# Two decoder layers: causal attention and retention, each followed by an MLP

A Trainium2 kernel in raw Bass, and a series of changes to it. Each change is traced through the code, then its result is given.

The sync engine streams 112 weight chunks through a ring of four `raw` slots; ACT and DVE split each chunk into `hi` and `lo`, and PE forms three products per operand pair into the `acc` banks. Activations are normalised by transposing `x` into `scr` banks, from which ACT writes `hT_hi` and DVE writes `hT_lo`. During the QKV and first output chunks, PE, ACT and DVE each walk the same `SCHEDULE` of slots, which places rotary, score, softmax and attend steps behind the weight matmuls. The engines run independent streams, and counted semaphores such as `qkT_ready`, `m_ready`, `pT_ready`, `o_ready` and `oT_ready` order every reuse of a `scr` bank or shared buffer.

## The inputs

The reference program's inputs, by name, type and shape:

~~~text
x: float32 [1, 256, 1024]
norm_mix_g: float32 [2, 1024]
norm_mlp_g: float32 [2, 1024]
a_w_qkv: float32 [1, 1024, 3072]
a_q_gain: float32 [1, 128]
a_k_gain: float32 [1, 128]
a_w_o: float32 [1, 1024, 1024]
r_w_in: float32 [1, 1024, 6144]
r_w_out: float32 [1, 2048, 1024]
mlp_w1: float32 [2, 1024, 4096]
mlp_w2: float32 [2, 4096, 1024]
~~~

## The kernel

This version passes the check below. Parts that the changes do not touch are left out, as marked.

~~~python
from contextlib import ExitStack, contextmanager
import numpy as np
import concourse.bass as bass
from concourse import mybir
F32 = mybir.dt.float32
F32R = mybir.dt.float32r
BF16 = mybir.dt.bfloat16
ACT = mybir.ActivationFunctionType
ALU = mybir.AluOpType
AX = mybir.AxisListType.X
P = 128
SEQ = 256
D = 1024
FF = 4096
TT = SEQ // P
KD = D // P
KF = FF // P
HA = 8
HR = 4
DK = D // HR
DV = 2 * D // HR
THETA = 10000.0
EPS = 1e-6
NEG = -1e30
RING = 4
AHEAD = RING - 1
CH = 2048
NC = 512
MC = 256
C_QKV = 0
C_WO = C_QKV + 12
C_W1 = [C_WO + 4, 80]
C_W2 = [C_W1[0] + 16, 96]
C_QK = C_W2[0] + 16
C_VG = C_QK + 8
C_WOUT = C_VG + 16
CHUNKS = 112
B_QKV = 0
B_WO = 12
B_W1 = [16, 64]
B_W2 = [32, 80]
B_QK = 36
B_VG = 44
B_WOUT = 60
TOK_WO = 6
TOK_VG = 10
TOK_WOUT = 18
TOK_W2 = [8, 20]
GAIN = [0, 2, 1, 3]
WO_ORDER = [(0, 0), (1, 0), (0, 1), (1, 1)]
WOUT_ORDER = [(0, 0), (0, 1), (0, 2), (1, 0), (1, 1), (1, 2), (0, 3), (1, 3)]
QKV_ORDER = [0, 2, 1, 3, 4, 5]
SLOTS = 4 * 6 + 4
def attention_schedule():
    at = [[] for _ in range(SLOTS)]
    for k in range(0, SLOTS, 2):
        at[k].append(("split", k // 2 + AHEAD))
    for b in range(4):
        for t in range(TT):
            p = 2 * b + t
            at[4 * b + 3 + t].append(("raw", p))
            at[4 * b + 4 + t].append(("rope", p))
            at[4 * b + 6 + t].append(("T", p))
    for i in range(4):
        at[4 * (4 + i // 2) + 3 + i % 2].append(("v", i))
    for h, (sc, tr, av) in enumerate([(12, 16, 20), (13, 17, 21), (14, 18, 22), (16, 19, 23),
                                      (20, 22, 24), (21, 23, 25), (22, 24, 26), (23, 25, 27)]):
        at[sc].append(("S", h))
        at[sc].append(("E", h))
        at[sc + 1].append(("N", h))
        at[tr].append(("P", h))
        at[av].append(("A", h))
    for k in range(20, SLOTS):
        h = k - 20
        if h >= 1:
            at[k].insert(0, ("O", h - 1))
    at[SLOTS - 1].append(("O", HA - 1))
    return at
SCHEDULE = attention_schedule()
class Ticks:
    def __init__(self, sem):
        self.sem, self.n, self.shift = sem, 0, 0
    def mark(self, instruction):
        instruction.then_inc(self.sem, 1)
        self.n += 1
        return self.n + self.shift
    def now(self):
        return self.n + self.shift
def program(nc, x_in, tables, norm_mix_g, norm_mlp_g, a_w_qkv, a_q_gain, a_k_gain, a_w_o, r_w_in,
            r_w_out, mlp_w1, mlp_w2, out):
    rope_a, rope_r, decay, causal, ident_in = tables
    with ExitStack() as ctx:
        def sb(name, shape, dt=F32):
            return ctx.enter_context(nc.sbuf_tensor(name, shape, dt))
        def sem(name):
            return ctx.enter_context(nc.semaphore(name))
        raw = sb("raw", [P, RING, CH])
        hi = sb("hi", [P, RING, CH], F32R)
        lo = sb("lo", [P, RING, CH], F32R)
        x = sb("x", [P, TT, D])
        hT_hi = sb("hT_hi", [P, KD, SEQ], F32R)
        hT_lo = sb("hT_lo", [P, KD, SEQ], F32R)
        stage_a = sb("stage_a", [P, 2, 512])
        stage_b = sb("stage_b", [P, 2, 512])
        decay_sb = sb("decay_sb", [P, HR, 384])
        pT = nc.alloc_sbuf_tensor_at("pT", [P, 4, 384], F32, offset=nc.sbuf_base - HR * 384 * 4)
        gain_rows = sb("gain_rows", [4 * KD, P])
        rope_r_sb = sb("rope_r_sb", [P, 2, 2, SEQ])
        sT = sb("sT", [P, 384])
        ident = sb("ident", [P, P])
        gcol = sb("gcol", [P, 4, KD])
        junk = sb("junk", [P, 512], BF16)
        ssq = sb("ssq", [P, TT, 2])
        nrm = sb("nrm", [P, 8, TT])
        half = sb("half", [P, 8])
        small = sb("small", [P, 64])
        sb("arena", [P, 2 * KF * SEQ])
        arena_at = nc.sbuf_base - 2 * KF * SEQ * 4
        def at(name, offset, shape, dt=F32):
            return nc.alloc_sbuf_tensor_at(name, shape, dt, offset=arena_at + offset)
        KB = 1024
        aT_hi = at("aT_hi", 0, [P, KF, SEQ], F32R)
        aT_lo = at("aT_lo", 32 * KB, [P, KF, SEQ], F32R)
        qkT = at("qkT", 0, [P, 2, HA, SEQ])
        v_att = at("v_att", 16 * KB, [P, TT, D])
        oT_hi = at("oT_hi", 24 * KB, [P, HA, SEQ], F32R)
        oT_lo = at("oT_lo", 32 * KB, [P, HA, SEQ], F32R)
        q_raw = at("q_raw", 40 * KB, [P, 2, 512])
# ... lines 129 to 140 left out
        acc = ctx.enter_context(nc.psum_tensor("acc", [P, 4, 512], F32))
        scr = ctx.enter_context(nc.psum_tensor("scr", [P, 4, 512], F32))
# ... lines 143 to 197 left out
        def token_chunks(w):
            return w.rearrange("(kg kt p) (n c) -> n kg p kt c", kt=4, p=P, c=NC)
        def feature_chunks(w):
            return w.rearrange("(kt p) (m c) -> m p kt c", p=P, c=MC)
# ... lines 202 to 205 left out
        def tok_view(ring, s):
            return ring[:, s, :].rearrange("p (kt c) -> p kt c", c=NC)
        def feat_view(ring, s):
            return ring[:, s, :].rearrange("p (kt c) -> p kt c", c=MC)
        block = ctx.enter_context(nc.Block())
        @block.sync
        def _(sp):
            def load(g, s, view, src):
                sp.wait_ge(lo_ready, 4 * g + (s + 1))
                sp.dma_start(view(raw, s), src).then_inc(raw_ready[s], 16)
            def load_w1(layer):
                with sp.Fori(0, 4) as i:
                    for s in range(RING):
                        load(i + C_W1[layer] // 4, s, feat_view, w1_w[layer][i * 4 + s])
            def load_w2(layer):
                with sp.Fori(0, 2) as n:
                    for kg in range(8):
                        load(n * 2 + (C_W2[layer] // 4 + kg // 4), kg % 4, tok_view,
                             w2_w[layer][n, kg])
            xv = x_in[0].rearrange("(t p) d -> p t d", p=P)
            def load_qkv(c):
                load(c // 4, c % 4, tok_view, qkv_w[QKV_ORDER[c // 2], c % 2])
# ... lines 228 to 255 left out
        def _(pool):
# ... lines 257 to 272 left out
            def power(dst, src, n):
                nonlocal npow
                npow += 1
                pool.wait_ge(var_ready, npow)
                nc.gpsimd.tensor_tensor(dst, src, half[:, 0:n], ALU.pow).then_inc(pow_ready, 1)
            def norm_power():
                power(nrm[:, 1, :], nrm[:, 0, :], TT)
            norm_power()
            pool.wait_ge(pl.sem, pl.now())
            for p_i in range(8):
# ... lines 283 to 294 left out
                power(small[:, 8 + 4 * (p_i % 2):12 + 4 * (p_i % 2)],
                      small[:, 4 * (p_i % 2):4 * (p_i % 2) + 4], 4)
            pool.wait_ge(oT_ready, HA)
            pool.dma_start(decay_sb[:], decay).then_inc(tables_r_in, 16)
            def mlp(layer):
                norm_power()
                with pool.Fori(0, 4) as i:
                    for s in range(4):
                        c = i * 4 + (16 * layer + s)
                        pool.wait_ge(relu_done, c + 1)
                        pool.wait_ge(aT_ready, c + 1)
                        nc.gpsimd.tensor_tensor(stage_b[:, s % 2, :], stage_a[:, s % 2, :],
                                                stage_a[:, s % 2, :], ALU.mult).then_inc(sq_ready, 1)
# ... lines 308 to 317 left out
            for h in range(HR):
                power(small[:, 20:22], small[:, 18:20], TT)
            mlp(1)
        @block.tensor
        def _(pe):
            pe.sem_inc(used, RING)
            def chunk_in(g, s):
                pe.wait_ge(lo_ready, 4 * g + (s + 1 + RING))
            def three(dst, a_hi, a_lo, b_hi, b_lo, first, last):
                nc.tensor.matmul(dst, a_hi, b_hi, start=first, stop=False)
                nc.tensor.matmul(dst, a_hi, b_lo, start=False, stop=False)
                return nc.tensor.matmul(dst, a_lo, b_hi, start=False, stop=last)
            def token_chunk(c_g, s, first, last, k0, bank0, slot, lhs, after=lambda t: None):
                chunk_in(c_g, s)
                for t in range(TT):
                    if first:
                        pe.wait_ge(acc_free, bank0 + (t + 1))
                    for kt in range(4):
                        k = k0 + kt
                        m = three(acc[:, slot + t, :],
                                  lhs[0][:, k, t * P:(t + 1) * P], lhs[1][:, k, t * P:(t + 1) * P],
                                  tok_view(hi, s)[:, kt, :], tok_view(lo, s)[:, kt, :],
                                  first and kt == 0, last and kt == 3)
                    if t == 0 and last:
                        m.then_inc(tok0_ready, 1)
                    if t == 1:
                        m.then_inc(used, 1)
                    after(t)
            def token_form(g0, s0, n_chunks, bank0, slot, lhs, before=lambda kg: None,
                           between=lambda kg: None):
                for kg in range(n_chunks):
                    before(kg)
                    token_chunk(g0 + (s0 + kg) // RING, (s0 + kg) % RING, kg == 0,
                                kg == n_chunks - 1, 4 * kg, bank0, slot, lhs)
                    between(kg)
            def feature_form(g, s, bank0, hT_need=None):
                chunk_in(g, s)
                pe.wait_ge(acc_free, bank0 + 1)
                for o in range(2):
                    for kt in range(KD):
                        if hT_need is not None and o == 0:
                            pe.wait_ge(hT_ready, hT_need + kt + 1)
                        m = three(acc[:, s, o * SEQ:(o + 1) * SEQ],
                                  feat_view(hi, s)[:, kt, o * P:(o + 1) * P],
                                  feat_view(lo, s)[:, kt, o * P:(o + 1) * P],
                                  hT_hi[:, kt, :], hT_lo[:, kt, :], kt == 0, kt == KD - 1)
                m.then_inc(used, 1)
            def transpose_x(norm, kts):
                for kt in kts:
                    pe.wait_ge(hT_ready, 8 * norm + kt + 1)
                    for t in range(TT):
                        if norm > 0:
                            pe.wait_ge(x_ready, 4 * (norm - 1) + 2 * (kt // 4) + t + 1)
                        m = nc.tensor.transpose(scr[:, kt % 4, t * P:(t + 1) * P],
                                                x[:, t, kt * P:(kt + 1) * P], ident[:])
                    m.then_inc(xT_ready, 1)
            def early_x(norm):
                return lambda kg: transpose_x(norm, range(4)) if kg == 0 else None
            hT = (hT_hi, hT_lo)
            pe.wait_ge(ident_in_sem, 16)
            pe.wait_ge(gains_in, 32)
            nc.tensor.transpose(acc[:, 0, 0:4 * KD], gain_rows[:],
                                ident[0:4 * KD, 0:4 * KD]).then_inc(gainsT_ready, 1)
            for n in range(2):
                pe.wait_ge(x_in_ready[n], 16)
                transpose_x(0, range(4 * n, 4 * n + 4))
            def transpose_rot(p_i):
                pe.wait_ge(rot_ready, p_i + 1)
                if p_i >= 1:
                    pe.wait_ge(qkT_ready, p_i)
                for h in range(4):
                    m = nc.tensor.transpose(scr[:, 0, h * P:(h + 1) * P],
                                            rot[:, p_i % 2, h * P:(h + 1) * P], ident[:])
                m.then_inc(rotT_ready, 1)
            def scores(h):
                pe.wait_ge(qkT_ready, 4 + 4 * (h // 4))
                if h >= 1:
                    pe.wait_ge(m_ready, h)
                nc.tensor.matmul(scr[:, 2, 0:P], qkT[:, 0, h, 0:P], qkT[:, 1, h, 0:P],
                                 start=True, stop=True)
                nc.tensor.matmul(scr[:, 2, P:384], qkT[:, 0, h, P:SEQ], qkT[:, 1, h, :],
                                 start=True, stop=True).then_inc(s_ready, 1)
            def transpose_p(h):
                pe.wait_ge(p_ready, h + 1)
                if h >= 1:
                    pe.wait_ge(pT_ready, h)
                b = scr[:, 1, :]
                p = probs[:, h % 3, :]
                nc.tensor.transpose(b[:, 0:P], p[:, 0:P], ident[:])
                nc.tensor.transpose(b[:, P:2 * P], p[:, P:2 * P], ident[:])
                nc.tensor.transpose(b[:, 2 * P:384], p[:, 2 * P:384], ident[:]).then_inc(pTp_ready, 1)
            def attend(h):
                pe.wait_ge(v_ready, 2 + 2 * (h // 4))
                pe.wait_ge(pT_ready, h + 1)
                if h >= 1:
                    pe.wait_ge(oT_ready, h)
                nc.tensor.matmul(scr[:, 3, 0:SEQ], v_att[:, 0, h * P:(h + 1) * P], pT[:, h % 4, 0:SEQ],
                                 start=True, stop=False)
                nc.tensor.matmul(scr[:, 3, P:SEQ], v_att[:, 1, h * P:(h + 1) * P],
                                 pT[:, h % 4, SEQ:384], start=False, stop=True).then_inc(o_ready, 1)
            def behind(k):
                for what, i in SCHEDULE[k]:
                    if what == "T":
                        transpose_rot(i)
                    elif what == "S":
                        scores(i)
                    elif what == "P":
                        transpose_p(i)
                    elif what == "A":
                        attend(i)
            pe.wait_ge(hT_ready, 4 + 8)
            for c in range(12):
                token_chunk(c // 4, c % 4, c % 2 == 0, c % 2 == 1, 4 * (c % 2), B_QKV + c // 2 * 2,
                            c // 2 * 2 % 4, hT, after=lambda t: behind(2 * c + t))
            oT = (oT_hi, oT_lo)
            for s, (n, kg) in enumerate(WO_ORDER):
                pe.wait_ge(oT_ready, 4 * kg + 4)
                token_chunk(C_WO // 4, s, kg == 0, kg == 1, 4 * kg, B_WO + 2 * n, 2 * n, oT,
                            after=lambda t: behind(24 + 2 * s + t) if s < 2 else
                            transpose_x(1, range(4)) if s == 3 and t == 0 else None)
            transpose_x(1, range(4, KD))
            def mlp(layer, norm):
                feature_form(C_W1[layer] // 4, 0, B_W1[layer], hT_need=4 + 8 * norm)
                for s in range(1, 4):
                    feature_form(C_W1[layer] // 4, s, B_W1[layer] + s)
                with pe.Fori(1, 4) as i:
                    for s in range(4):
                        feature_form(i + C_W1[layer] // 4, s, i * 4 + (B_W1[layer] + s))
                for n in range(2):
                    token_form(C_W2[layer] // 4 + 2 * n, 0, 8, B_W2[layer] + 2 * n, 2 * n,
                               (aT_hi, aT_lo),
                               before=(lambda kg: pe.wait_ge(aT_ready, 2 + 16 * layer + 2 * kg + 2))
                               if n == 0 else (lambda kg: None),
                               between=early_x(norm + 1) if n == 1 and layer == 0 else (lambda kg: None))
            mlp(0, 1)
            transpose_x(2, range(4, KD))
# ... lines 454 to 458 left out
            def z_transposes(h, t):
                pe.wait_ge(z_ready, h * 2 + (t + 1))
                pe.wait_ge(zT_ready, h * 2 + (t + 1))
                for a in range(4):
                    m = nc.tensor.transpose(scr[:, 3, a * P:(a + 1) * P],
                                            sg[:, t, a * P:(a + 1) * P], ident[:])
                m.then_inc(zTp_ready, 1)
            def head(h, first):
                token_form(h + C_VG // 4, 0, 2, h * 4 + B_VG, 0, hT)
                pe.wait_ge(k_cur_ready, h + 1)
                if not first:
                    pe.wait_ge(sT_ready, h)
                for half_d in range(2):
                    nc.tensor.matmul(scr[:, 0, 0:SEQ], k_cur[:, half_d, 0:P],
                                     qk_r[:, bass.ds(h, 1), half_d, :].rearrange("p a t -> p (a t)"),
                                     start=half_d == 0, stop=half_d == 1)
                for half_d in range(2):
                    m = nc.tensor.matmul(scr[:, 0, SEQ:384], k_cur[:, half_d, P:SEQ],
                                         qk_r[:, bass.ds(h, 1), half_d, P:SEQ].rearrange("p a t -> p (a t)"),
                                         start=half_d == 0, stop=half_d == 1)
                m.then_inc(sr_ready, 1)
                if not first:
                    z_transposes(h - 1, 0)
                token_form(h + C_VG // 4, 2, 2, h * 4 + (B_VG + 2), 2, hT,
                           between=lambda kg: z_transposes(h - 1, 1) if not first and kg == 0 else None)
                pe.wait_ge(sT_ready, h + 1)
                pe.wait_ge(v_r_ready, h * 2 + 2)
                nc.tensor.matmul(scr[:, 1, :], sT[:, 0:P], v_r[:, 0, :],
                                 start=True, stop=True).then_inc(y_ready, 1)
                nc.tensor.matmul(scr[:, 2, :], sT[:, P:SEQ], v_r[:, 0, :], start=True, stop=False)
                nc.tensor.matmul(scr[:, 2, :], sT[:, SEQ:384], v_r[:, 1, :],
                                 start=False, stop=True).then_inc(y_ready, 1)
            head(0, True)
            with pe.Fori(1, HR) as h:
                head(h, False)
            for c, (n, kg) in enumerate(WOUT_ORDER):
                pe.wait_ge(zT_ready, 1 + 2 * (kg + 1))
                token_chunk(C_WOUT // 4 + c // 4, c % 4, kg == 0, kg == 3, 4 * kg, B_WOUT + 2 * n,
                            2 * n, (zT_hi, zT_lo),
                            after=lambda t: z_transposes(HR - 1, c - 1) if c in (1, 2) and t == 1 else
                            transpose_x(3, range(4)) if c == 7 and t == 0 else None)
            transpose_x(3, range(4, KD))
            mlp(1, 3)
        @block.scalar
        def _(act):
            def split(g, s):
                act.wait_ge(raw_ready[s], g * 16 + 16)
                act.wait_ge(used, 4 * g + (s + 1))
                nc.scalar.activation(hi[:, s, :], raw[:, s, :], ACT.Copy).then_inc(hi_ready, 1)
            def split_ahead(g, s):
                split(g + (s + AHEAD) // RING, (s + AHEAD) % RING)
            def norm_hi(norm, kts):
                for kt in kts:
                    act.wait_ge(xT_ready, 8 * norm + kt + 1)
                    nc.scalar.activation(hT_hi[:, kt, :], scr[:, kt % 4, 0:SEQ], ACT.Copy,
                                         scale=gcol[:, GAIN[norm], kt:kt + 1]).then_inc(hT_hi_ready, 1)
            def norm_squares(norm):
                for t in range(TT):
                    for n in range(2):
                        if norm + t + n > 0:
                            act.wait_ge(ssq_ready, 4 * norm + 2 * t + n)
                        nc.scalar.activation(junk[:], x[:, t, n * NC:(n + 1) * NC], ACT.Square,
                                             accum_out=ssq[:, t, n:n + 1]).then_inc(ssq_ready, 1)
            act.dma_start(ident[:], ident_in).then_inc(ident_in_sem, 16)
            for i, g in enumerate((norm_mix_g, norm_mlp_g)):
                act.dma_start(gain_rows[i * 2 * KD:(i + 1) * 2 * KD, :],
                              g.rearrange("l (kt p) -> (l kt) p", p=P)).then_inc(gains_in, 16)
            act.wait_ge(gainsT_ready, 1)
            nc.scalar.copy(gcol[:].rearrange("p a b -> p (a b)"), acc[:, 0, 0:4 * KD]).then_inc(gcol_ready, 1)
            split(0, 0)
            act.wait_ge(gcol_ready, 1)
            norm_hi(0, range(KD))
            split(0, 1)
            norm_squares(0)
            split(0, 2)
            def raw_copy(p_i):
                j, t = p_i // 2, p_i % 2
                if t == 0:
                    act.wait_ge(tok0_ready, j + 1)
                else:
                    act.wait_ge(used, 2 * j + 2 + RING)
                bank = acc[:, p_i % 4, :]
                if p_i >= 2:
                    act.wait_ge(rot_ready, p_i - 1)
                nc.scalar.copy(q_raw[:, p_i % 2, :], bank).then_inc(raw_qk, 1)
                nc.scalar.activation(stage_a[:, p_i % 2, :], bank, ACT.Square).then_inc(raw_qk, 1)
            def v_copy(i):
                j, t = 4 + i // 2, i % 2
                if t == 0:
                    act.wait_ge(tok0_ready, j + 1)
                else:
                    act.wait_ge(used, 2 * j + 2 + RING)
                if i == 0:
                    act.wait_ge(r_ready, 1)
                nc.scalar.activation(v_att[:, t, i // 2 * 512:(i // 2 + 1) * 512], acc[:, i, :], ACT.Copy,
                                     scale=nrm[:, 1, t:t + 1]).then_inc(v_ready, 1)
            def store_qkT(p_i):
                j, t = p_i // 2, p_i % 2
                act.wait_ge(rotT_ready, p_i + 1)
                nc.scalar.copy(qkT[:, j % 2, 4 * (j // 2):4 * (j // 2) + 4, t * P:(t + 1) * P],
                               scr[:, 0, :].rearrange("p (h t) -> p h t", t=P)
                               ).then_inc(qkT_ready, 1)
            def exponentials(h):
                act.wait_ge(m_ready, h + 1)
                for t, (a, b) in enumerate(((0, P), (P, 384))):
                    nc.scalar.activation(probs[:, h % 3, a:b], probs[:, h % 3, a:b], ACT.Exp,
                                         bias=small[:, 48 + 2 * (h % 4) + t:49 + 2 * (h % 4) + t],
                                         scale=small[:, 24 + 8 * t + h:25 + 8 * t + h],
                                         accum_out=small[:, 56 + 2 * (h % 4) + t:57 + 2 * (h % 4) + t]
                                         ).then_inc(e_ready, 1)
            def store_pT(h):
                act.wait_ge(pTp_ready, h + 1)
                if h >= 4:
                    act.wait_ge(o_ready, h - 3)
                nc.scalar.copy(pT[:, h % 4, :], scr[:, 1, 0:384]).then_inc(pT_ready, 1)
            def head_hi(h):
                act.wait_ge(o_ready, h + 1)
                nc.scalar.activation(oT_hi[:, h, :], scr[:, 3, 0:SEQ], ACT.Copy).then_inc(oT_hi_ready, 1)
            for k in range(SLOTS):
                for what, i in SCHEDULE[k]:
                    if what == "split":
                        split(i // 4, i % 4)
                    elif what == "raw":
                        raw_copy(i)
                    elif what == "T":
                        store_qkT(i)
                    elif what == "v":
                        v_copy(i)
                    elif what == "E":
                        exponentials(i)
                    elif what == "P":
                        store_pT(i)
                    elif what == "O":
                        head_hi(i)
            for s in range(2, 4):
                split_ahead(C_WO // 4, s)
            norm_hi(1, range(KD))
            def mlp(layer, norm):
                act.wait_ge(x_ready, 4 * norm)
                norm_squares(norm)
                with act.Fori(0, 4) as i:
                    for s in range(4):
# ... lines 601 to 606 left out
                for n in range(2):
                    for kg in range(8):
                        if layer == 0 or n == 0 or kg < 8 - AHEAD:
                            split_ahead(C_W2[layer] // 4 + 2 * n + kg // 4, kg % 4)
                        if layer == 0 and n == 1 and kg == 2:
                            norm_hi(norm + 1, range(4))
            mlp(0, 1)
            norm_hi(2, range(4, KD))
# ... lines 615 to 618 left out
            def store_zT(h, t):
                act.wait_ge(zTp_ready, h * 2 + (t + 1))
                nc.scalar.activation(zT_hi[:, bass.ds(h * 4, 4), t * P:(t + 1) * P],
                                     scr[:, 3, :].rearrange("p (a t) -> p a t", t=P),
                                     ACT.Copy).then_inc(zT_hi_ready, 1)
            def head(h, first):
                act.wait_ge(qk_r_ready, h * 2 + 14)
# ... lines 626 to 631 left out
                for t in range(TT):
# ... lines 633 to 638 left out
                    nc.scalar.activation(v_r[:, t, :], acc[:, t, :], ACT.Copy,
                                         scale=nrm[:, 2, t:t + 1]).then_inc(v_r_ready, 1)
                if not first:
                    store_zT(h - 1, 0)
                split_ahead(h + C_VG // 4, 2)
                if not first:
                    store_zT(h - 1, 1)
                split_ahead(h + C_VG // 4, 3)
                for t in range(TT):
                    if t == 0:
                        act.wait_ge(tok0_ready, h * 2 + (TOK_VG + 2))
                    else:
                        act.wait_ge(used, h * 4 + (C_VG + 4 + RING))
                    nc.scalar.activation(sg[:, t, :], acc[:, 2 + t, :], ACT.Silu,
                                         scale=nrm[:, 1, t:t + 1]).then_inc(sg_ready, 1)
                for t in range(TT):
                    act.wait_ge(y_ready, h * 2 + (t + 1))
                    if t == 1:
                        act.wait_ge(yss_ready, h * 2 + 1)
                    elif not first:
                        act.wait_ge(z_ready, h * 2)
                    nc.scalar.activation(junk[:], scr[:, 1 + t, :], ACT.Square,
                                         accum_out=small[:, 16 + t:17 + t]).then_inc(yss_ready, 1)
            act.wait_ge(r_ready, 3)
# ... lines 663 to 670 left out
            mlp(1, 3)
        @block.vector
        def _(dve):
            dve.sem_inc(lo_ready, RING)
            dve.sem_inc(hT_ready, 4)
            dve.sem_inc(acc_free, 4)
            dve.sem_inc(aT_ready, 2)
            dve.sem_inc(zT_ready, 1)
            def split(g, s):
                dve.wait_ge(hi_ready, 4 * g + (s + 1))
                nc.vector.tensor_tensor(lo[:, s, :], raw[:, s, :], hi[:, s, :].bitcast(F32),
                                        ALU.subtract).then_inc(lo_ready, 1)
            def split_ahead(g, s):
                split(g + (s + AHEAD) // RING, (s + AHEAD) % RING)
            def norm_lo(norm, kts):
                for kt in kts:
                    dve.wait_ge(hT_hi_ready, 8 * norm + kt + 1)
                    nc.vector.scalar_tensor_tensor(hT_lo[:, kt, :], scr[:, kt % 4, 0:SEQ],
                                                   gcol[:, GAIN[norm], kt:kt + 1],
                                                   hT_hi[:, kt, :].bitcast(F32), ALU.mult,
                                                   ALU.subtract).then_inc(hT_ready, 1)
            def own(instruction):
                dve.wait_ge(dv.sem, dv.mark(instruction))
            npow = 0
            def power_done():
                nonlocal npow
                npow += 1
                dve.wait_ge(pow_ready, npow)
            def norm_factors(norm):
                dve.wait_ge(ssq_ready, 4 * norm + 4)
                own(nc.vector.tensor_tensor(nrm[:, 0, :], ssq[:, :, 0], ssq[:, :, 1], ALU.add))
                nc.vector.tensor_scalar(nrm[:, 0, :], nrm[:, 0, :], 1.0 / D, EPS, ALU.mult,
                                        ALU.add).then_inc(var_ready, 1)
                power_done()
                own(nc.vector.tensor_tensor(nrm[:, 2, :], nrm[:, 1, :], nrm[:, 1, :], ALU.mult))
                own(nc.vector.tensor_scalar(nrm[:, 3, :], nrm[:, 2, :], 1.0 / P, None, ALU.mult))
                nc.vector.tensor_scalar(nrm[:, 4, :], nrm[:, 2, :], 1.0 / DV, None,
                                        ALU.mult).then_inc(r_ready, 1)
                dve.wait_ge(r_ready, norm + 1)
            split(0, 0)
            norm_lo(0, range(KD))
            split(0, 1)
            norm_factors(0)
            split(0, 2)
            def head_variance(p_i):
                t = p_i % 2
                ss = small[:, 4 * (p_i % 2):4 * (p_i % 2) + 4]
                dve.wait_ge(raw_qk, 2 * p_i + 2)
                dve.sem_inc(acc_free, 1)
                own(nc.vector.reduce_sum(ss, stage_a[:, p_i % 2, :].rearrange("p (h d) -> p h d", d=P),
                                         axis=AX))
                nc.vector.tensor_scalar(ss, ss, nrm[:, 3, t:t + 1], EPS, ALU.mult,
                                        ALU.add).then_inc(var_ready, 1)
            def rope(p_i):
                j, t = p_i // 2, p_i % 2
                u4 = stage_b[:, p_i % 2, :].rearrange("p (h d) -> p h d", d=P)
# ... lines 727 to 739 left out
                else:
                    own(nc.vector.tensor_scalar(pw, pw, nrm[:, 1, t:t + 1], None, ALU.mult))
                    nc.vector.tensor_tensor(r4, r4, pw.unsqueeze(2).broadcast_to([P, 4, P]),
                                            ALU.mult).then_inc(rot_ready, 1)
            def v_left(i):
                dve.wait_ge(v_ready, i + 1)
                dve.sem_inc(acc_free, 1)
            def masked(h):
# ... lines 748 to 750 left out
                mx = small[:, 40 + 2 * (h % 4):42 + 2 * (h % 4)]
                for t, (a, b) in enumerate(((0, P), (P, 384))):
                    dv.mark(nc.vector.tensor_tensor_reduce(
                        out=probs[:, h % 3, a:b], in0=scr[:, 2, a:b], in1=mask[:, a:b], scale=1.0,
                        scalar=-3e38, op0=ALU.add, op1=ALU.max, accum_out=mx[:, t:t + 1]))
                dve.wait_ge(dv.sem, dv.now())
                fq = small[:, 24:40].rearrange("p (t h) -> p t h", t=2)[:, :, h]
                nc.vector.scalar_tensor_tensor(small[:, 48 + 2 * (h % 4):50 + 2 * (h % 4)], mx, -1.0, fq,
                                               ALU.mult, ALU.mult).then_inc(m_ready, 1)
            def normalised(h):
                dve.wait_ge(e_ready, 2 * h + 2)
                rs = small[:, 56 + 2 * (h % 4):58 + 2 * (h % 4)]
                own(nc.vector.reciprocal(rs, rs))
                for t, (a, b) in enumerate(((0, P), (P, 384))):
                    i = nc.vector.tensor_scalar(probs[:, h % 3, a:b], probs[:, h % 3, a:b],
                                                rs[:, t:t + 1], None, ALU.mult)
                i.then_inc(p_ready, 1)
            def head_lo(h):
                dve.wait_ge(oT_hi_ready, h + 1)
                nc.vector.tensor_tensor(oT_lo[:, h, :], scr[:, 3, 0:SEQ], oT_hi[:, h, :].bitcast(F32),
                                        ALU.subtract).then_inc(oT_ready, 1)
            for k in range(SLOTS):
                for what, i in SCHEDULE[k]:
                    if what == "split":
                        split(i // 4, i % 4)
                    elif what == "raw":
                        head_variance(i)
                    elif what == "rope":
                        rope(i)
                    elif what == "v":
                        v_left(i)
                    elif what == "S":
                        masked(i)
                    elif what == "N":
                        normalised(i)
                    elif what == "O":
                        head_lo(i)
            def update_x(stage, n, c_last, slot, n_tok, scale=None, tiles=range(TT)):
                for t in tiles:
                    if t == 0:
# ... lines 791 to 793 left out
                    xs = x[:, t, n * NC:(n + 1) * NC]
                    if scale is None:
                        i = nc.vector.tensor_tensor(xs, acc[:, slot + t, :], xs, ALU.add)
                    else:
# ... lines 798 to 808 left out
            norm_lo(1, range(4, KD))
            def mlp(layer, norm):
                norm_factors(norm)
                with dve.Fori(0, 4) as i:
                    for s in range(4):
# ... lines 814 to 851 left out
            def z_lo(h, t):
                dve.wait_ge(zT_hi_ready, h * 2 + (t + 1))
                k = bass.ds(h * 4, 4)
                nc.vector.tensor_tensor(zT_lo[:, k, t * P:(t + 1) * P],
                                        scr[:, 3, :].rearrange("p (a t) -> p a t", t=P),
                                        zT_hi[:, k, t * P:(t + 1) * P].bitcast(F32),
                                        ALU.subtract).then_inc(zT_ready, 1)
# ... lines 859 to 884 left out
            def own_r(instruction, h, k):
                instruction.then_inc(dv.sem, 1)
                dve.wait_ge(dv.sem, h * 2 + (dv.n + k + 1))
# ... lines 888 to 906 left out
    def angles(width):
        h = width // 2
        inv = (f(THETA) ** (-np.arange(h, dtype=f) / f(h))).astype(f)
        a = (pos[:, None] * inv[None, :]).astype(f).astype(np.float64)
        return np.cos(a), np.sin(a)
# ... lines 912 to 926 left out
_INS = ["x", "norm_mix_g", "norm_mlp_g", "a_w_qkv", "a_q_gain", "a_k_gain", "a_w_o", "r_w_in",
        "r_w_out", "mlp_w1", "mlp_w2"]
def kernel(**inputs):
# ... lines 930 to 936 left out
    for n, a in named.items():
        arrays[f"in_{n}"] = a
        aps[n] = nc.dram_tensor(f"in_{n}", a.shape, mybir.dt.from_np(a.dtype), kind="ExternalInput").ap()
    out = nc.dram_tensor("out_x", (1, SEQ, D), F32, kind="ExternalOutput").ap()
# ... lines 941 to 944 left out
~~~

## The check

Each version is built for the chip and then run in the instruction-level simulator with its race detector on. The run must end, and the outputs must be finite and agree with the reference within bounds. A version can fail by a data race (a PSUM bank conflict among them), a semaphore race, a deadlock, NaN or inf, wrong values, a read of memory that it has not written, or a refusal by the build. The simulator fills memory that was never written with NaN and refuses most reads of bytes that still belong to an earlier tile.

## Change 1, to the kernel above

~~~diff
--- before.py
+++ after.py
@@ -46,6 +46,7 @@
 TOK_VG = 10
 TOK_WOUT = 18
 TOK_W2 = [8, 20]
+BANK_O = [3, 0]
 GAIN = [0, 2, 1, 3]
 WO_ORDER = [(0, 0), (1, 0), (0, 1), (1, 1)]
 WOUT_ORDER = [(0, 0), (0, 1), (0, 2), (1, 0), (1, 1), (1, 2), (0, 3), (1, 3)]
@@ -409,11 +410,14 @@
             def attend(h):
                 pe.wait_ge(v_ready, 2 + 2 * (h // 4))
                 pe.wait_ge(pT_ready, h + 1)
-                if h >= 1:
-                    pe.wait_ge(oT_ready, h)
-                nc.tensor.matmul(scr[:, 3, 0:SEQ], v_att[:, 0, h * P:(h + 1) * P], pT[:, h % 4, 0:SEQ],
+                if h == 1:
+                    pe.wait_ge(qkT_ready, 8)
+                if h >= 2:
+                    pe.wait_ge(oT_ready, h - 1)
+                bank = scr[:, BANK_O[h % 2], :]
+                nc.tensor.matmul(bank[:, 0:SEQ], v_att[:, 0, h * P:(h + 1) * P], pT[:, h % 4, 0:SEQ],
                                  start=True, stop=False)
-                nc.tensor.matmul(scr[:, 3, P:SEQ], v_att[:, 1, h * P:(h + 1) * P],
+                nc.tensor.matmul(bank[:, P:SEQ], v_att[:, 1, h * P:(h + 1) * P],
                                  pT[:, h % 4, SEQ:384], start=False, stop=True).then_inc(o_ready, 1)
             def behind(k):
                 for what, i in SCHEDULE[k]:
@@ -425,8 +429,9 @@
                         transpose_p(i)
                     elif what == "A":
                         attend(i)
-            pe.wait_ge(hT_ready, 4 + 8)
             for c in range(12):
+                if c < 2:
+                    pe.wait_ge(hT_ready, 4 + 4 * (c + 1))
                 token_chunk(c // 4, c % 4, c % 2 == 0, c % 2 == 1, 4 * (c % 2), B_QKV + c // 2 * 2,
                             c // 2 * 2 % 4, hT, after=lambda t: behind(2 * c + t))
             oT = (oT_hi, oT_lo)
@@ -573,7 +578,7 @@
                 nc.scalar.copy(pT[:, h % 4, :], scr[:, 1, 0:384]).then_inc(pT_ready, 1)
             def head_hi(h):
                 act.wait_ge(o_ready, h + 1)
-                nc.scalar.activation(oT_hi[:, h, :], scr[:, 3, 0:SEQ], ACT.Copy).then_inc(oT_hi_ready, 1)
+                nc.scalar.activation(oT_hi[:, h, :], scr[:, BANK_O[h % 2], 0:SEQ], ACT.Copy).then_inc(oT_hi_ready, 1)
             for k in range(SLOTS):
                 for what, i in SCHEDULE[k]:
                     if what == "split":
@@ -767,7 +772,7 @@
                 i.then_inc(p_ready, 1)
             def head_lo(h):
                 dve.wait_ge(oT_hi_ready, h + 1)
-                nc.vector.tensor_tensor(oT_lo[:, h, :], scr[:, 3, 0:SEQ], oT_hi[:, h, :].bitcast(F32),
+                nc.vector.tensor_tensor(oT_lo[:, h, :], scr[:, BANK_O[h % 2], 0:SEQ], oT_hi[:, h, :].bitcast(F32),
                                         ALU.subtract).then_inc(oT_ready, 1)
             for k in range(SLOTS):
                 for what, i in SCHEDULE[k]:
~~~

The change alternates the output of `attend` between `scr` banks 3 and 0, loosens its `oT_ready` wait by one head, and lets the first QKV chunk start on half of `hT`. Two things are to be checked: whether `attend` writes bank 0 only after every `store_qkT` and earlier odd-head read of it, and whether chunk `c` reads only `hT_hi` and `hT_lo` columns that its `hT_ready` wait covers.

`store_qkT` reads `scr[:, 0, :]` and raises `qkT_ready` once for each of eight `p_i`; the last is in slot 19. The first odd head is 1, in slot 21, and `pe.wait_ge(qkT_ready, 8)` stands before its matmuls. For later heads `pe.wait_ge(oT_ready, h - 1)` asks for heads 0 to h - 2. `head_lo` raises `oT_ready` and itself waits for `oT_hi_ready` at h + 1, so both readers of head h - 2, the previous user of the bank, are done. `attend`, `head_hi` and `head_lo` take the same `BANK_O[h % 2]`. Bank 0 is free at every odd head.

`hT_ready` starts at 4, and `norm_lo` adds one per `kt`, each after `hT_hi_ready` for that `kt`. Chunk 0 waits for 8, which stands for `kt` 0 to 3; its `k0` is 0, so it reads `k` 0 to 3. Chunk 1 waits for 12 and reads `k` 4 to 7. Later chunks follow that wait in PE's stream, so each column is written before it is read.

Verdict: it passes the check.

Result: the version passed the check.

## Change 2, on top of change 1

~~~diff
--- before.py
+++ after.py
@@ -60,23 +60,26 @@
         for t in range(TT):
             p = 2 * b + t
             at[4 * b + 3 + t].append(("raw", p))
-            at[4 * b + 4 + t].append(("rope", p))
-            at[4 * b + 6 + t].append(("T", p))
+            at[4 * b + 5 + t].append(("rope", p))
+            at[4 * b + 7 + t].append(("T", p))
     for i in range(4):
         at[4 * (4 + i // 2) + 3 + i % 2].append(("v", i))
-    for h, (sc, tr, av) in enumerate([(12, 16, 20), (13, 17, 21), (14, 18, 22), (16, 19, 23),
-                                      (20, 22, 24), (21, 23, 25), (22, 24, 26), (23, 25, 27)]):
-        at[sc].append(("S", h))
-        at[sc].append(("E", h))
-        at[sc + 1].append(("N", h))
-        at[tr].append(("P", h))
-        at[av].append(("A", h))
-    for k in range(20, SLOTS):
-        h = k - 20
-        if h >= 1:
-            at[k].insert(0, ("O", h - 1))
-    at[SLOTS - 1].append(("O", HA - 1))
+    for h in range(HA):
+        at[S_AT[h]] += [("S", h), ("E", h)]
+        at[S_AT[h] + 1].append(("N", h))
+        at[P_AT[h]].append(("P", h))
+        at[A_AT[h]].append(("A", h))
+        if O_AT[h] is not None:
+            at[O_AT[h]].append(("O", h))
+    first_to_last = ["O", "split", "N", "T", "v", "raw", "A", "P", "S", "rope", "E"]
+    for k in range(SLOTS):
+        at[k].sort(key=lambda what: (first_to_last.index(what[0]), what[1]))
+    at[SLOTS - 1] += [("O", HA - 2), ("O", HA - 1)]
     return at
+S_AT = [14, 15, 16, 18, 20, 21, 23, 24]
+P_AT = [16, 17, 18, 20, 23, 24, 25, 26]
+A_AT = [20, 21, 21, 22, 24, 25, 26, 27]
+O_AT = [21, 22, 22, 23, 26, 27, None, None]
 SCHEDULE = attention_schedule()
 class Ticks:
     def __init__(self, sem):
@@ -429,9 +432,8 @@
                         transpose_p(i)
                     elif what == "A":
                         attend(i)
+            pe.wait_ge(hT_ready, 4 + 8)
             for c in range(12):
-                if c < 2:
-                    pe.wait_ge(hT_ready, 4 + 4 * (c + 1))
                 token_chunk(c // 4, c % 4, c % 2 == 0, c % 2 == 1, 4 * (c % 2), B_QKV + c // 2 * 2,
                             c // 2 * 2 % 4, hT, after=lambda t: behind(2 * c + t))
             oT = (oT_hi, oT_lo)
~~~

The change delays `rope` and `T` by one slot, places the attention steps from tables, sorts each slot by step kind, and restores the single `hT_ready` wait. Two things are to be checked: whether each engine's slot order lets every wait be met by steps that the other engines reach, and whether `probs`, `pT`, `rot` and the `scr` banks are reused only after their last readers.

Each `O` of heads 0 to 5 sorts to the front of its slot; `O6` and `O7` end slot 27. From h = 2 `attend(h)` needs `head_lo(h - 2)`: `A` in slots 21, 22, 24, 25, 26, 27 needs `O` in 21, 22, 22, 23, 26, 27. The `A` feeding that `O` is in 20, 21, 21, 22, 24, 25, an earlier slot each time. `N` comes one slot after `S`, `P` at least one after `N`, `A` at least one after `P`, and `T` two after `rope`. In slot 20 `T7` sorts before `S4`. No wait looks forward, so all are met.

On PE `P` of head h precedes `S` of head h + 3 (16/18, 17/20, 18/21, 20/23, 23/24), which frees `probs[:, h % 3]`. `store_pT` waits for `o_ready` at h - 3, which frees `pT[:, h % 4]`. `T` of pair p - 2 shares a slot with `raw` of p and sorts first, so `raw_qk` for p follows the read of `rot[:, p % 2]`. `qkT_ready`, `pT_ready`, `m_ready` and `oT_ready` guard the `scr` banks.

Verdict: it passes the check.

Result: the version passed the check.

## Change 3, on top of change 2

~~~diff
--- before.py
+++ after.py
@@ -46,7 +46,6 @@
 TOK_VG = 10
 TOK_WOUT = 18
 TOK_W2 = [8, 20]
-BANK_O = [3, 0]
 GAIN = [0, 2, 1, 3]
 WO_ORDER = [(0, 0), (1, 0), (0, 1), (1, 1)]
 WOUT_ORDER = [(0, 0), (0, 1), (0, 2), (1, 0), (1, 1), (1, 2), (0, 3), (1, 3)]
@@ -76,9 +75,9 @@
         at[k].sort(key=lambda what: (first_to_last.index(what[0]), what[1]))
     at[SLOTS - 1] += [("O", HA - 2), ("O", HA - 1)]
     return at
-S_AT = [14, 15, 16, 18, 20, 21, 23, 24]
+S_AT = [14, 14, 16, 18, 20, 21, 23, 24]
 P_AT = [16, 17, 18, 20, 23, 24, 25, 26]
-A_AT = [20, 21, 21, 22, 24, 25, 26, 27]
+A_AT = [21, 22, 22, 23, 25, 26, 27, 27]
 O_AT = [21, 22, 22, 23, 26, 27, None, None]
 SCHEDULE = attention_schedule()
 class Ticks:
@@ -413,14 +412,11 @@
             def attend(h):
                 pe.wait_ge(v_ready, 2 + 2 * (h // 4))
                 pe.wait_ge(pT_ready, h + 1)
-                if h == 1:
-                    pe.wait_ge(qkT_ready, 8)
-                if h >= 2:
-                    pe.wait_ge(oT_ready, h - 1)
-                bank = scr[:, BANK_O[h % 2], :]
-                nc.tensor.matmul(bank[:, 0:SEQ], v_att[:, 0, h * P:(h + 1) * P], pT[:, h % 4, 0:SEQ],
+                if h >= 1:
+                    pe.wait_ge(oT_ready, h)
+                nc.tensor.matmul(scr[:, 3, 0:SEQ], v_att[:, 0, h * P:(h + 1) * P], pT[:, h % 4, 0:SEQ],
                                  start=True, stop=False)
-                nc.tensor.matmul(bank[:, P:SEQ], v_att[:, 1, h * P:(h + 1) * P],
+                nc.tensor.matmul(scr[:, 3, P:SEQ], v_att[:, 1, h * P:(h + 1) * P],
                                  pT[:, h % 4, SEQ:384], start=False, stop=True).then_inc(o_ready, 1)
             def behind(k):
                 for what, i in SCHEDULE[k]:
@@ -580,7 +576,7 @@
                 nc.scalar.copy(pT[:, h % 4, :], scr[:, 1, 0:384]).then_inc(pT_ready, 1)
             def head_hi(h):
                 act.wait_ge(o_ready, h + 1)
-                nc.scalar.activation(oT_hi[:, h, :], scr[:, BANK_O[h % 2], 0:SEQ], ACT.Copy).then_inc(oT_hi_ready, 1)
+                nc.scalar.activation(oT_hi[:, h, :], scr[:, 3, 0:SEQ], ACT.Copy).then_inc(oT_hi_ready, 1)
             for k in range(SLOTS):
                 for what, i in SCHEDULE[k]:
                     if what == "split":
@@ -774,7 +770,7 @@
                 i.then_inc(p_ready, 1)
             def head_lo(h):
                 dve.wait_ge(oT_hi_ready, h + 1)
-                nc.vector.tensor_tensor(oT_lo[:, h, :], scr[:, BANK_O[h % 2], 0:SEQ], oT_hi[:, h, :].bitcast(F32),
+                nc.vector.tensor_tensor(oT_lo[:, h, :], scr[:, 3, 0:SEQ], oT_hi[:, h, :].bitcast(F32),
                                         ALU.subtract).then_inc(oT_ready, 1)
             for k in range(SLOTS):
                 for what, i in SCHEDULE[k]:
~~~

The change returns `attend`, `head_hi` and `head_lo` to `scr` bank 3 with a wait for `oT_ready` at `h`, and moves one score step and the `A` slots. Two things are to be checked: whether each `attend(h)` can have `head_lo(h - 1)` finish while PE waits in the slots of `A_AT` and `O_AT`, and whether the later `A` slots still satisfy the `o_ready` waits of `store_pT`.

`attend(h)` waits for `head_lo(h - 1)`. From h = 1 the `A` slots are 22, 22, 23, 25, 26, 27, 27, and the `O` of the head before is in 21, 22, 22, 23, 26, 27, 27. Each of those waits for `attend(h - 1)`, which PE has issued already. `O` sorts first in its slot, and `O6` in slot 27 stands behind `O5` alone. What else lies ahead of it on ACT and DVE, but for an earlier `O`, therefore belongs to earlier slots, whose PE steps (`S5` in 21, `P6` in 25, `P7` in 26) come before the waiting `attend`. Every `head_lo(h - 1)` can finish while PE stands still, and `oT_ready` at h means that bank 3 has no reader left.

`store_pT` of heads 4 to 7 is in slots 23 to 26 and waits for `o_ready` at 1 to 4. Those counts come from `attend(0)` to `attend(3)` in slots 21, 22, 22 and 23, each an earlier slot. `scores(1)` in slot 14 waits for `m_ready` at 1, from `masked(0)`, which leads `masked(1)` on DVE.

Verdict: it passes the check.

Result: the version passed the check.

## Change 4, on top of change 2

~~~diff
--- before.py
+++ after.py
@@ -76,9 +76,9 @@
         at[k].sort(key=lambda what: (first_to_last.index(what[0]), what[1]))
     at[SLOTS - 1] += [("O", HA - 2), ("O", HA - 1)]
     return at
-S_AT = [14, 15, 16, 18, 20, 21, 23, 24]
+S_AT = [14, 14, 16, 18, 20, 21, 23, 24]
 P_AT = [16, 17, 18, 20, 23, 24, 25, 26]
-A_AT = [20, 21, 21, 22, 24, 25, 26, 27]
+A_AT = [21, 22, 22, 23, 25, 26, 27, 27]
 O_AT = [21, 22, 22, 23, 26, 27, None, None]
 SCHEDULE = attention_schedule()
 class Ticks:
@@ -374,7 +374,8 @@
                             pe.wait_ge(x_ready, 4 * (norm - 1) + 2 * (kt // 4) + t + 1)
                         m = nc.tensor.transpose(scr[:, kt % 4, t * P:(t + 1) * P],
                                                 x[:, t, kt * P:(kt + 1) * P], ident[:])
-                    m.then_inc(xT_ready, 1)
+                        if t == 1:
+                            m.then_inc(xT_ready, 1)
             def early_x(norm):
                 return lambda kg: transpose_x(norm, range(4)) if kg == 0 else None
             hT = (hT_hi, hT_lo)
@@ -432,8 +433,9 @@
                         transpose_p(i)
                     elif what == "A":
                         attend(i)
-            pe.wait_ge(hT_ready, 4 + 8)
             for c in range(12):
+                if c < 2:
+                    pe.wait_ge(hT_ready, 4 + 4 * (c + 1))
                 token_chunk(c // 4, c % 4, c % 2 == 0, c % 2 == 1, 4 * (c % 2), B_QKV + c // 2 * 2,
                             c // 2 * 2 % 4, hT, after=lambda t: behind(2 * c + t))
             oT = (oT_hi, oT_lo)
~~~

The change moves score step 1 and the `A` slots, puts the `xT_ready` increment inside the `t` loop, and splits the first `hT_ready` wait over two chunks. Two things are to be checked: whether the new `A_AT` slots leave the `oT_ready` and `o_ready` waits satisfiable in every engine's order, and whether chunk 0 reads only `hT_hi` and `hT_lo` columns covered by `hT_ready` at 8.

`A_AT` is now 21, 22, 22, 23, 25, 26, 27, 27, and `attend(h)` from h = 2 waits for `head_lo(h - 2)`. Heads 2 to 7 need `O0` to `O5`, in slots 21, 22, 22, 23, 26, 27, always at the front of a slot no later than the waiting `A`. `O0` waits for `A0` in its own slot, and `A0` needs only `v_ready` at 2 from slot 20 and `pT_ready` at 1 from slot 16. `O1` and `O2` need `A1` and `A2`, and of the `O` steps `A2` needs only `O0`; `O3` needs `A3`, which needs `O1`. `store_pT` of heads 4 to 7, slots 23 to 26, takes `o_ready` 1 to 4 from slots 21, 22, 22, 23. No engine waits on a step behind its own waiter.

In `transpose_x` the inner `t` loop ends at 1, so `xT_ready` rises on the same second transpose. `hT_ready` starts at 4, so 8 means that `norm_lo` has done `kt` 0 to 3. Chunk 0 has `k0` 0 and reads `k` 0 to 3; chunk 1 waits for 12 and reads 4 to 7.

Verdict: it passes the check.

Result: the version passed the check.

## Change 5, on top of change 2

~~~diff
--- before.py
+++ after.py
@@ -76,9 +76,9 @@
         at[k].sort(key=lambda what: (first_to_last.index(what[0]), what[1]))
     at[SLOTS - 1] += [("O", HA - 2), ("O", HA - 1)]
     return at
-S_AT = [14, 15, 16, 18, 20, 21, 23, 24]
+S_AT = [14, 14, 16, 18, 20, 21, 23, 24]
 P_AT = [16, 17, 18, 20, 23, 24, 25, 26]
-A_AT = [20, 21, 21, 22, 24, 25, 26, 27]
+A_AT = [21, 22, 22, 23, 25, 26, 27, 27]
 O_AT = [21, 22, 22, 23, 26, 27, None, None]
 SCHEDULE = attention_schedule()
 class Ticks:
@@ -367,14 +367,16 @@
                                   hT_hi[:, kt, :], hT_lo[:, kt, :], kt == 0, kt == KD - 1)
                 m.then_inc(used, 1)
             def transpose_x(norm, kts):
-                for kt in kts:
-                    pe.wait_ge(hT_ready, 8 * norm + kt + 1)
-                    for t in range(TT):
+                for t in range(TT):
+                    for kt in kts:
+                        if t == 0:
+                            pe.wait_ge(hT_ready, 8 * norm + kt + 1)
                         if norm > 0:
                             pe.wait_ge(x_ready, 4 * (norm - 1) + 2 * (kt // 4) + t + 1)
                         m = nc.tensor.transpose(scr[:, kt % 4, t * P:(t + 1) * P],
                                                 x[:, t, kt * P:(kt + 1) * P], ident[:])
-                    m.then_inc(xT_ready, 1)
+                        if t == 1:
+                            m.then_inc(xT_ready, 1)
             def early_x(norm):
                 return lambda kg: transpose_x(norm, range(4)) if kg == 0 else None
             hT = (hT_hi, hT_lo)
~~~

The change moves score step 1 and the `A` slots, and makes `t` the outer loop of `transpose_x`. Two things are to be checked: whether the new slots let every `m_ready`, `oT_ready` and `o_ready` wait be met in each engine's order, and whether `transpose_x` can pass all its first-pass `hT_ready` waits before it raises `xT_ready`, with one `scr` bank per `kt` of a call.

`scores(1)` joins `scores(0)` in slot 14 and waits for `m_ready` at 1. `masked(0)` raises it, and on DVE it leads `masked(1)`; `scores(2)` in slot 16 takes `m_ready` at 2 from slot 14. `attend(2)` to `attend(7)`, slots 22, 23, 25, 26, 27, 27, wait for `oT_ready` 1 to 6 from `O0` to `O5`, slots 21, 22, 22, 23, 26, 27, at the slot fronts. Those `O` steps wait for `A0` to `A5` in 21, 22, 22, 23, 25, 26, each ahead of the waiting `attend` on PE. `store_pT` of heads 4 to 7 in 23 to 26 needs `A0` to `A3`. Every wait is met.

A call of `transpose_x` has four consecutive `kt`, hence four banks `kt % 4`. `hT_ready` starts at 4, so its first-pass waits ask for `norm_lo` four steps back: the previous call's steps, or the initial 4 in the first call. Its own `xT_ready` is not needed. In the second pass each increment sits on the last write into that bank, and PE completes matmuls in program order.

Verdict: it passes the check.

Result: the version passed the check.

## Change 6, on top of change 2

~~~diff
--- before.py
+++ after.py
@@ -76,9 +76,9 @@
         at[k].sort(key=lambda what: (first_to_last.index(what[0]), what[1]))
     at[SLOTS - 1] += [("O", HA - 2), ("O", HA - 1)]
     return at
-S_AT = [14, 15, 16, 18, 20, 21, 23, 24]
+S_AT = [14, 14, 16, 18, 20, 21, 23, 24]
 P_AT = [16, 17, 18, 20, 23, 24, 25, 26]
-A_AT = [20, 21, 21, 22, 24, 25, 26, 27]
+A_AT = [21, 22, 22, 23, 25, 26, 27, 27]
 O_AT = [21, 22, 22, 23, 26, 27, None, None]
 SCHEDULE = attention_schedule()
 class Ticks:
@@ -367,14 +367,16 @@
                                   hT_hi[:, kt, :], hT_lo[:, kt, :], kt == 0, kt == KD - 1)
                 m.then_inc(used, 1)
             def transpose_x(norm, kts):
-                for kt in kts:
-                    pe.wait_ge(hT_ready, 8 * norm + kt + 1)
-                    for t in range(TT):
+                for t in range(TT):
+                    for kt in kts:
+                        if t == 0:
+                            pe.wait_ge(hT_ready, 8 * norm + kt + 1)
                         if norm > 0:
                             pe.wait_ge(x_ready, 4 * (norm - 1) + 2 * (kt // 4) + t + 1)
                         m = nc.tensor.transpose(scr[:, kt % 4, t * P:(t + 1) * P],
                                                 x[:, t, kt * P:(kt + 1) * P], ident[:])
-                    m.then_inc(xT_ready, 1)
+                        if t == 1:
+                            m.then_inc(xT_ready, 1)
             def early_x(norm):
                 return lambda kg: transpose_x(norm, range(4)) if kg == 0 else None
             hT = (hT_hi, hT_lo)
@@ -432,8 +434,9 @@
                         transpose_p(i)
                     elif what == "A":
                         attend(i)
-            pe.wait_ge(hT_ready, 4 + 8)
             for c in range(12):
+                if c < 2:
+                    pe.wait_ge(hT_ready, 4 + 4 * (c + 1))
                 token_chunk(c // 4, c % 4, c % 2 == 0, c % 2 == 1, 4 * (c % 2), B_QKV + c // 2 * 2,
                             c // 2 * 2 % 4, hT, after=lambda t: behind(2 * c + t))
             oT = (oT_hi, oT_lo)
~~~

The change moves score step 1 and the `A` slots, makes `t` the outer loop of `transpose_x`, and splits the first `hT_ready` wait over two chunks. Two things are to be checked: whether the new slots leave every `oT_ready` and `o_ready` wait satisfiable, and whether the `hT_ready` and `xT_ready` counts still cover each `scr` bank and each `hT_hi` and `hT_lo` column when used.

`attend(h)` from h = 2 needs `O` of head h - 2: slots 22, 23, 25, 26, 27, 27 against 21, 22, 22, 23, 26, 27, with `O` first in its slot. These `O` steps need `A0` to `A5` in 21, 22, 22, 23, 25, 26, all earlier on PE than the `attend` that waits. `attend(1)` asks for `qkT_ready` at 8, which `scores(4)` in slot 20 has already met. `store_pT` of heads 4 to 7, slots 23 to 26, needs `attend(0)` to `attend(3)`, none later than slot 23. All are satisfiable.

Each `transpose_x` call covers four banks. A first-pass wait for `8 * norm + kt + 1`, with the initial 4, means that `norm_lo` has finished the bank's previous `transpose_x` output. `xT_ready` rises on the `t == 1` transpose, the bank's last write, before `norm_hi` reads it. `transpose_x(1, range(4))` also follows `oT_ready` at 8, so attention has left the banks. Chunk 0 waits for 8, `kt` 0 to 3, and reads `k` 0 to 3; chunk 1 waits for 12 and reads 4 to 7.

Verdict: it passes the check.

Result: the version passed the check.

## Change 7, to the kernel above

~~~diff
--- before.py
+++ after.py
@@ -686,7 +686,7 @@
                 for kt in kts:
                     dve.wait_ge(hT_hi_ready, 8 * norm + kt + 1)
                     nc.vector.scalar_tensor_tensor(hT_lo[:, kt, :], scr[:, kt % 4, 0:SEQ],
-                                                   gcol[:, GAIN[norm], kt:kt + 1],
+                                                   gcol[:, norm, kt:kt + 1],
                                                    hT_hi[:, kt, :].bitcast(F32), ALU.mult,
                                                    ALU.subtract).then_inc(hT_ready, 1)
             def own(instruction):
~~~

The change makes `norm_lo` take its gain from `gcol[:, norm]`, while `norm_hi` keeps `gcol[:, GAIN[norm]]`. Two things are to be checked: whether `norm_hi` and `norm_lo` scale by the same gain for each `norm`, so that `hT_lo` is the rounding remainder of `hT_hi`, and whether block `norm` of `gcol` holds the gain of that normalisation as `gain_rows` is loaded.

`norm_hi` writes `hT_hi` as `scr` times `gcol[:, GAIN[norm], kt:kt + 1]`. `norm_lo` writes `hT_lo` as `scr` times `gcol[:, norm, kt:kt + 1]` minus `hT_hi`. `GAIN` is `[0, 2, 1, 3]`, so the two agree for norms 0 and 3 and differ for 1 and 2. There `hT_lo` is no longer a rounding remainder: it is the difference of two gains times `scr`, and `hT_hi` plus `hT_lo` equals `scr` scaled by block `norm`. `three` adds the products of `hT_hi` and `hT_lo` with the weights' `hi`, so PE computes with that sum, except that the small product with the weights' `lo` still sees `hT_hi` alone.

`norm_mix_g` fills `gain_rows` 0 to 15 and `norm_mlp_g` rows 16 to 31, eight rows per layer. Block 1 is therefore the mixer gain of layer 1 and block 2 the MLP gain of layer 0. Norm 1 feeds `mlp(0, 1)` and norm 2 the retention heads, so block `norm` is the other one's gain in both. All waits and increments stand, the run ends, and the first MLP and the retention layer work on wrongly scaled inputs.

Verdict: it gives wrong values.

Result: the version gave wrong values.

~~~text
output 0 (1, 256, 1024): relative error 8.316e-02 (under 2e-2 is asked for); farthest at (0, 4, 943): 2.4948437213897705 for 1.3684661388397217
~~~

## Change 8, on top of change 2

~~~diff
--- before.py
+++ after.py
@@ -367,14 +367,16 @@
                                   hT_hi[:, kt, :], hT_lo[:, kt, :], kt == 0, kt == KD - 1)
                 m.then_inc(used, 1)
             def transpose_x(norm, kts):
-                for kt in kts:
-                    pe.wait_ge(hT_ready, 8 * norm + kt + 1)
-                    for t in range(TT):
+                for t in range(TT):
+                    for kt in kts:
+                        if t == 0:
+                            pe.wait_ge(hT_ready, 8 * norm + kt + 1)
                         if norm > 0:
                             pe.wait_ge(x_ready, 4 * (norm - 1) + 2 * (kt // 4) + t + 1)
                         m = nc.tensor.transpose(scr[:, kt % 4, t * P:(t + 1) * P],
                                                 x[:, t, kt * P:(kt + 1) * P], ident[:])
-                    m.then_inc(xT_ready, 1)
+                        if t == 1:
+                            m.then_inc(xT_ready, 1)
             def early_x(norm):
                 return lambda kg: transpose_x(norm, range(4)) if kg == 0 else None
             hT = (hT_hi, hT_lo)
@@ -432,8 +434,9 @@
                         transpose_p(i)
                     elif what == "A":
                         attend(i)
-            pe.wait_ge(hT_ready, 4 + 8)
             for c in range(12):
+                if c < 2:
+                    pe.wait_ge(hT_ready, 4 + 4 * (c + 1))
                 token_chunk(c // 4, c % 4, c % 2 == 0, c % 2 == 1, 4 * (c % 2), B_QKV + c // 2 * 2,
                             c // 2 * 2 % 4, hT, after=lambda t: behind(2 * c + t))
             oT = (oT_hi, oT_lo)
~~~

The change makes `t` the outer loop of `transpose_x` and lets the first two QKV chunks wait for `hT_ready` at 8 and 12 in turn. Two things are to be checked: whether the first-pass `hT_ready` waits are all reachable before the call's first `xT_ready` increment, and whether chunk 0 touches only `hT_hi` and `hT_lo` columns already written when `hT_ready` reaches 8.

`transpose_x` is called with `kt` 0 to 3 or 4 to 7, and in the `t == 0` pass it waits for `hT_ready` at `8 * norm + kt + 1`. DVE starts that semaphore at 4 and `norm_lo` adds one per `kt`. For norm 0 the first call waits for 1 to 4, which stand from the start. The second waits for 5 to 8, which follow from the first call's four `xT_ready` increments through `norm_hi` and `norm_lo`. For later norms the first call waits for steps 4 to 7 of the norm before. All are reachable with no increment of the waiting call. Each increment is then on the `t == 1` transpose, the last into bank `kt % 4`, and no other `kt` of the call uses that bank.

Chunk 0 waits for `4 + 4 * (c + 1)`, which is 8: four `norm_lo` steps, `kt` 0 to 3, each after its `hT_hi_ready`. Its `k0` is `4 * (c % 2)` = 0, and `kt` adds 0 to 3, for both `t`. Chunk 1 waits for 12 and reads `k` 4 to 7. Both chunks read written columns only.

Verdict: it passes the check.

Result: the version passed the check.
